# A change to a kernel

A Trainium2 kernel in raw Bass. Each change is traced through the code before it is run; then its result is given, and at the end why.

## The inputs

From the reference program:

~~~python
D_MODEL = 1024
BATCH = 1
SEQ = 512
DEPTH = 2
N_MIXERS = 3
BLOCK = 128
ROPE_THETA = 500000.0
ROPE_FRAC = 4
EPS = 1e-6
NEG_INF = -1e30
A_HEADS = 8
A_QK_DIM = 128
A_ROPE_DIM = A_QK_DIM // ROPE_FRAC
A_NOPE_DIM = A_QK_DIM - A_ROPE_DIM
A_V_DIM = 128
A_KV_RANK = 256
IDX_HEADS = 16
IDX_DIM = 64
TOPK_MAX = 256
B_HEADS = 16
B_KV_HEADS = 4
B_HEAD_DIM = 64
B_WINDOW = 128
C_HEADS = 8
C_HEAD_DIM = 128
C_BRANCHES = ((128, 1), (512, 4), (2048, 16))
MEM_LEN = 256
MEM_HEADS = 4
MEM_HEAD_DIM = 64
MEM_WIDTH = MEM_HEADS * MEM_HEAD_DIM
D_FF = 2816
CONV_WIDTH = 3
MIX_WIDTH = 1024
OUT_IN = MIX_WIDTH + MEM_WIDTH
A_SPLITS = (A_HEADS * A_QK_DIM, A_KV_RANK, A_ROPE_DIM, IDX_HEADS * IDX_DIM, IDX_DIM, IDX_HEADS, MEM_WIDTH)
B_SPLITS = (B_HEADS * B_HEAD_DIM, B_KV_HEADS * B_HEAD_DIM, B_KV_HEADS * B_HEAD_DIM, MEM_WIDTH)
C_SPLITS = (C_HEADS * C_HEAD_DIM, C_HEADS * C_HEAD_DIM, C_HEADS * C_HEAD_DIM, MEM_WIDTH)
N_A = len(range(0, DEPTH, N_MIXERS))
EXPAND = 2
def setup_inputs(seed=0):
    out = dict(first_inputs(seed))
    for name, value in second_inputs(seed + 1).items():
        if name != "x":
            out[name + "_2"] = value
    return out
def setup_inputs(seed=0):
    import zlib
    import numpy as np
    out = dict(_drawn_inputs(seed))
    spreads = {}
    factors = {'g_mem': 8.0,
     'a_kv_norm': 6.797,
     'b_sinks': 5.94,
     'f_conv_b': 2.875,
     'a_norm_2': 5.295,
     'kv_norm_2': 64.0,
     'cmp_pos_k_2': 58.858,
     'cmp_pos_v_2': 30.176,
     'b_norm_2': 64.0,
     'final_norm_2': 29.799,
     'g_ffn': 3.87}
    for name, (base, spread) in spreads.items():
        noise = np.random.default_rng([zlib.crc32(name.encode()), seed]).standard_normal(out[name].shape)
        drawn = base * np.exp(spread * noise) if base else spread * noise
        out[name] = __import__('jax').numpy.asarray(drawn.astype(out[name].dtype))
    for name, factor in factors.items():
        out[name] = (out[name] * factor).astype(out[name].dtype)
    return out
~~~

## The kernel

This version passes the check below. Parts that the changes do not touch are left out, as marked.

~~~python
import concourse.bass as bass
from concourse import mybir
from contextlib import ExitStack
P = 128
S = 512
D = 1024
DT = D // P
NB = S // P
CB = 8
CW = CB * P
MEM = 256
FT = 2816 // P
CT = 2048 // P
DOWN_CHUNKS = -(-FT // CB)
OT = 10
OUT_CHUNKS = DT * OT // CB
EPS = 1e-6
NEG = -1e30
TAKEN = -3e38
TOPK = 128
NCMP = 32
FPAD = 544
TWO_PI = 6.283185307179586
PI_HI = 6.28125
PI_LO = TWO_PI - PI_HI
# ... lines 26 to 45 stand in the diff
for _name, _count in ROPES:
    RP[_name] = _t
    _t += _count
# ... lines 49 to 53 left out
BEHIND = {"affn": "aout", "bmix": "down0", "bffn": "bout", "final1": "down1", "kv2": "cout",
# ... lines 55 to 59 left out
USED = {name: sum(dict(NORMS)[n] for n in QUEUE[:k]) for k, name in enumerate(QUEUE)}
SBASE = [sum(k for n, k in NORMS[:q] if n not in PLAIN) for q in range(len(NORMS) + 1)]
HFBASE = {"ckv": 0}
# ... lines 63 to 69 stand in the diff
    _t += _count
POOL_CHUNKS = {"mem": (CH["mem"], CH["aq"] + 2), "aq": (CH["aq"] + 2, CH["aout"] + 2), "bq": (CH["bq"] + 2, CH["bout"] + 2)}
# ... lines 72 to 74 left out
        self.name, self.tiles, self.chunks, self.dv, self.scale = name, tiles, chunks, dv, scale
# ... lines 76 to 87 left out
        hh, b, _ = self.units[u]
        return b * (P // self.dv) + hh
    def keys(self, j):
        _, b, branch = self.units[j]
# ... lines 92 to 98 left out
        self.name, self.tiles, self.dv, self.scale, self.m, self.out0 = name, tiles, 64, 64.0 ** -0.5, 8, 0
# ... lines 100 to 105 left out
        branch, b = self.steps[k]
# ... lines 107 to 112 left out
        here = {bank for bank, _ in self.turned_columns(s)}
# ... lines 114 to 118 left out
    pair = [(hh, b) for hh in range(2) for b in range(NB)]
# ... lines 120 to 127 left out
    made["nq"] = Sweep("nq", 8, tile, done)
# ... lines 129 to 134 left out
VC, NVEC = {}, 0
for _name, _count in VECS:
# ... lines 137 to 140 left out
for _name, _count in CONSTS:
# ... lines 142 to 144 left out
SHUF64 = [(i + 8) % 16 if i < 16 else i for i in range(32)]
class At:
    def __init__(self, base, i=0, per=0):
        assert per % 2 == 0
        self.v = base + i * per if per else base
        self.par = base % 2
        self.half = base // 2 + i * (per // 2) if per else base // 2
        self.args = (base, i, per)
    def __add__(self, k):
        return At(self.args[0] + k, *self.args[1:])
class Links:
    def __init__(self, eng, sem):
        self.eng, self.sem, self.n, self.shift = eng, sem, 0, 0
# ... lines 158 to 166 left out
        self.shift, self.at = i * per, self.n
# ... lines 168 to 170 left out
def build(nc, wstream, xin, memin, posin, vecin, cstin, tab2in, out):
    f32, f32r, i32 = mybir.dt.float32, mybir.dt.float32r, mybir.dt.int32
    ALU, ACT = mybir.AluOpType, mybir.ActivationFunctionType
    ds = bass.ds
    place = [-(-nc.sbuf_base // 32) * 32]
    def put(name, cols, dt=f32, at=None):
        if at is None:
            at, place[0] = place[0], place[0] + -(-4 * cols // 32) * 32
            assert place[0] <= nc.sbuf_top, (name, place[0] - nc.sbuf_top)
        return nc.alloc_sbuf_tensor_at(name, [P, cols], dt, offset=at)
# ... lines 181 to 191 stand in the diff
    s_sb, p_sb, pT = put("s_sb", 2 * S, at=sc0), put("p_sb", 2 * S, at=sc0 + 4 * KB), put("pT", 2 * S, at=sc0 + 8 * KB)
    o_sb, qraw, rtmp = put("o_sb", S, at=sc0 + 12 * KB), put("qraw", S, at=sc0 + 14 * KB), put("rtmp", S, at=sc0 + 16 * KB)
    qs, qn = put("qs", 2 * S, at=sc0 + 18 * KB), put("qn", 2 * S, at=sc0 + 22 * KB)
    vraw, ysb = put("vraw", S, at=sc0 + 26 * KB), put("ysb", S, at=sc0 + 28 * KB)
    om = put("om", S, at=sc0 + 26 * KB)
    ktmp = put("ktmp", 2 * S, at=sc0 + 4 * KB)
# ... lines 198 to 203 left out
    kvf = put("kvf", 2 * S, at=sc0 + 24 * KB)
    g0 = place[0]
    half = FT * S * 4
    place[0] += 2 * half
    g1 = g0 + half
    tab64, fac_mem = put("tab64", 2 * S), put("fac_mem", MEM)
# ... lines 210 to 217 left out
    widx = put("widx", NB * 16)
# ... lines 219 to 232 left out
    b_k, b_v = put("b_k", 8 * S, at=g0 + 20 * KB), put("b_v", NB * 256, at=g0 + 36 * KB)
    fold = [put("fold_k", 4 * FPAD, at=g0), put("fold_v", 4 * FPAD, at=g0 + 16 * FPAD)]
    win = put("win", 2 * CW, at=sc0 + 16 * KB)
# ... lines 236 to 241 stand in the diff
    gate = put("gate", NB * 48, at=g1 + 34 * KB)
    hidx, hidt = put("hidx", 2 * P, at=g1 + 36 * KB), put("hidt", 2 * P, at=g1 + 37 * KB)
    hidf = [put("hidf_k", 2 * P, at=g1 + 38 * KB), put("hidf_v", 2 * P, at=g1 + 43 * KB)]
    hid_hi, hid_lo = put("hid_hi", 4 * P, f32r, at=g1 + 39 * KB), put("hid_lo", 4 * P, f32r, at=g1 + 41 * KB)
    zsil = put("zsil", 8 * S, at=g1)
# ... lines 247 to 252 left out
    def V(name, k=0):
        return vec[:, VC[name] + k:VC[name] + k + 1]
# ... lines 255 to 263 left out
    MX, NEGM = range(2)
    def of_pass(tile, g, r, n=1):
        return tile[:, (g % 2) * 8 + r:(g % 2) * 8 + r + n]
    with ExitStack() as ctx:
        def sem(name):
            return ctx.enter_context(nc.semaphore(name))
        def bank(name):
            return ctx.enter_context(nc.psum_tensor(name, [P, 512], f32))
        pj = [bank("pj0"), bank("pj1")]
        ps = [bank("ps0"), bank("ps1")]
        pt = [bank("pt0"), bank("pt1")]
        po = [bank("po0"), bank("po1")]
# ... lines 276 to 281 left out
        chunk_used = sem("chunk_used")
        pj_free = [sem("pj_free0"), sem("pj_free1")]
# ... lines 284 to 290 left out
        kv_scaled, silu_ready, rck_ready, folded = (
            sem("kv_scaled"), sem("silu_ready"), sem("rck_ready"), sem("folded"))
# ... lines 293 to 303 left out
        step_copied, step_valued = sem("step_copied"), sem("step_valued")
        om_ready = sem("om_ready")
# ... lines 306 to 312 stand in the diff
        hid_x, hid_th, hid_f, hid_turned, hid_hi_ready, hid_ready = (
            sem(n) for n in ("hid_x", "hid_th", "hid_f", "hid_turned", "hid_hi_ready", "hid_ready"))
        gate_done = sem("gate_done")
# ... lines 316 to 323 left out
        def all_normed(eng, name):
            for m in (-2, -1):
                eng.wait_ge(*normed(name, dict(NORMS)[name] + m))
        @block.sync
        def _(sp):
# ... lines 329 to 339 left out
            with sp.Fori(1, NCHUNKS // 2) as i:
                for par in range(2):
                    c = At(par, i, 2)
                    sp.wait_ge(lo_ready, c.v + 1)
                    sp.dma_start(raw[:, par * CW:(par + 1) * CW],
                                 wstream[ds(c.v, 1), :, :].rearrange("a p c -> p (a c)")).then_inc(chunk_loaded[par], 16)
# ... lines 346 to 350 left out
        NORM = {
            "mem": (memT, MEM, "g_mem", 0, memn_hi, memn_lo), "amix": (xT, S, "g_mix", 0, h_hi, h_lo),
            "ckv": (ckv, S, "a_kv_norm", 0, c_hi, c_lo), "affn": (xT, S, "g_ffn", 0, h_hi, h_lo),
            "bmix": (xT, S, "g_mix", DT, h_hi, h_lo), "bffn": (xT, S, "g_ffn", DT, h_hi, h_lo),
# ... lines 355 to 361 stand in the diff
            eng.sem_inc(settled, 1)
        def chunks_of(j):
            def last(m):
# ... lines 365 to 400 left out
        NSA = ATT["nq"]
# ... lines 402 to 448 left out
            def split_lo(c):
                pool.wait_ge(hi_ready, c.v + 1)
                pool.wait_ge(lo_ready, c.v + 2)
                here = slice(c.par * CW, (c.par + 1) * CW)
                nc.gpsimd.tensor_tensor(w_lo[:, here], raw[:, here], w_hi[:, here].bitcast(f32),
                                        ALU.subtract).then_inc(lo_ready, 1)
# ... lines 455 to 489 left out
        def _(act):
            act.sem_inc(sq_used, 2)
            def split_hi(c):
                if isinstance(c.v, int) and c.v >= NCHUNKS:
                    return
                act.wait_ge(chunk_loaded[c.par], c.half * 16 + 16)
                act.wait_ge(chunk_used, c.v + 1)
                nc.scalar.activation(w_hi[:, c.par * CW:(c.par + 1) * CW], raw[:, c.par * CW:(c.par + 1) * CW],
                                     ACT.Copy).then_inc(hi_ready, 1)
# ... lines 499 to 509 left out
            def gained(name, i, j):
                src, n, gain, first, hi, _ = NORM[name]
                m = i * 2 + j
                scale = gg[:, sl(m, 1)] if name == "conv" else vec[:, sl(m + VC[gain] + first, 1)]
                settle(act)
                nc.scalar.activation(hi[:, sl(m * n, n)], src[:, sl(m * n, n)], ACT.Copy,
                                     scale=scale).then_inc(hhi_ready, 1)
# ... lines 517 to 528 left out
            def turn(t, c, number, dst, src, n=S, func=ACT.Copy, scale=1.0, taken=False):
                if not taken:
                    take(vraw[:, 0:n], t, c, n)
                act.wait_ge(v_turned, number + 1)
                return nc.scalar.activation(dst, src, func, scale=scale)
            def bank3(number, lo, n):
                return pt[number % 2][:, :].rearrange("p (b c) -> p b c", b=NB)[:, :, lo:lo + n]
# ... lines 536 to 811 left out
            with act.Fori(0, CT) as i:
# ... lines 813 to 817 left out
                act.wait_ge(pj_free[t.par], (t + 2).half + 2)
                nc.scalar.activation(fd[:, :], zr[:, :], ACT.Silu).then_inc(silu_ready, 1)
                split_hi(c + 5)
                act.wait_ge(pj_free[(t + 3).par], (t + 3).half + 2)
                settle(act)
                nc.scalar.activation(G_hi[:, ds(i * S, S)], fg[:, :], ACT.Copy).then_inc(g_hi_ready, 1)
# ... lines 824 to 827 left out
            def window_hi(k):
                which, part = pieces[k]
# ... lines 830 to 835 stand in the diff
                split_hi(c + 2)
                act.wait_ge(kv_scaled, k + 1)
                here = slice(t.par * S, t.par * S + S)
                for g in range(2):
                    at, rows = (2 * pair + g) * FPAD, slice(g * 64, g * 64 + 64)
# ... lines 841 to 866 stand in the diff
                        rows = slice(b * NCMP, (b + 1) * NCMP)
# ... lines 868 to 900 stand in the diff
        def _(dve):
            link = Links(dve, dve_step)
            for b in range(2):
                dve.sem_inc(pj_free[b], 1)
# ... lines 905 to 907 left out
            dve.sem_inc(roped, 1)
# ... lines 909 to 911 left out
            def split_lo(c):
                if isinstance(c.v, int) and c.v >= NCHUNKS:
                    return
                dve.wait_ge(hi_ready, c.v + 1)
                here = slice(c.par * CW, (c.par + 1) * CW)
                nc.vector.tensor_tensor(w_lo[:, here], raw[:, here], w_hi[:, here].bitcast(f32),
                                        ALU.subtract).then_inc(lo_ready, 1)
            def complete(c):
                dve.wait_ge(chunk_used, c.v + 3)
            def means(name):
                k = dict(NORMS)[name]
                blocks = NORM[name][1] // P
                if name in BEHIND:
                    dve.wait_ge(rest_used, list(BEHIND).index(name) + 1)
# ... lines 926 to 944 left out
            def lowest(name, m, j):
                src, n, gain, first, hi, lo = NORM[name]
                s = SBASE[NQ[name]] + m
                dve.wait_ge(hhi_ready, s + 1)
                scale = gg[:, sl(m, 1)] if name == "conv" else vec[:, sl(m + VC[gain] + first, 1)]
                here = sl(m * n, n)
                settle(dve)
                nc.vector.scalar_tensor_tensor(out=lo[:, here], in0=src[:, here], scalar=scale,
                                               in1=hi[:, here].bitcast(f32), op0=ALU.mult,
                                               op1=ALU.subtract).then_inc(h_ready[j], 1)
            def have_factor(name):
                dve.wait_ge(fac_ready, SPREADS.index(name) + 1)
            def scaled(name, dst, t, n=S):
                nc.vector.tensor_tensor(dst, pj[t.par][:, 0:n], fac[name][:, 0:n], ALU.mult).then_inc(pj_free[t.par], 1)
# ... lines 959 to 975 left out
            def apply(name):
# ... lines 977 to 982 left out
                dve.wait_ge(factor_ready, STATS.index(name) + 1)
# ... lines 984 to 1003 left out
                    if m:
                        low(m - 1)
# ... lines 1006 to 1025 stand in the diff
                if ph.name in ("amem", "bmem"):
                    return
                t = query_at(ph, i, j)[1]
                par = j % 2
                dst, src = qs[:, par * S:(par + 1) * S], qn[:, par * S:(par + 1) * S]
                tab, mask = {"aq": (tab128, SHUF128), "bq": (tab_b, SHUF64), "nq": (tab64, SHUF64)}[ph.name]
                if half == 0:
                    rope_start(dst, src, tab, mask, t)
                else:
                    rope_end(dst, tab).then_inc(roped, 1)
            def take_query(ph, i, j):
                c, t = query_at(ph, i, j)
                dve.wait_ge(chunk_used, c.v + 3)
# ... lines 1039 to 1158 left out
            def sweep_pass(t, p):
# ... lines 1160 to 1163 left out
                dst = om if p else o_sb
                part = nc.vector.tensor_tensor(dst[:, :].rearrange("p (r c) -> p r c", r=8),
                                               po[(t * 3 + p) % 2][:, :].rearrange("p (r c) -> p r c", r=8),
                                               c.unsqueeze(2).broadcast_to([P, 8, 64]), ALU.mult)
                if p:
                    part.then_inc(om_ready, 1)
                    dve.wait_ge(om_ready, t * 2 + p)
                    part = nc.vector.tensor_tensor(o_sb[:, :], o_sb[:, :], om[:, :], ALU.add)
                part.then_inc(o_scaled, 1)
# ... lines 1173 to 1177 left out
            def gated_lo(t):
                here = slice(t * S, (t + 1) * S)
                dve.wait_ge(out_hi, NSA.first_tile + t + 1)
# ... lines 1181 to 1187 stand in the diff
                take_query(NSA, 0, 1)
                split_lo(At(CH["nq"] + 2))
# ... lines 1190 to 1328 left out
                last = nc.vector.tensor_scalar(kidx[:, hh * S:(hh + 1) * S], ktmp[:, S:2 * S], V("half", hh), None,
                                               ALU.mult)
# ... lines 1331 to 1394 left out
            dve.wait_ge(rs_ready, STATS.index("ckv") + 1)
# ... lines 1396 to 1411 left out
            dve.wait_ge(rs_ready, STATS.index("bmix") + 1)
# ... lines 1413 to 1416 left out
            for k in range(4):
                c, t = At(CH["bfront"] + k), At(TL["bfront"] + k)
# ... lines 1419 to 1425 stand in the diff
                        dve.wait_ge(v_turned, TN["bv"] + 1)
                    scaled("bmix", vraw[:, :], t)
# ... lines 1428 to 1432 left out
            def convolved(i, o, first=False):
                for e in range(2):
# ... lines 1435 to 1439 left out
                    dve.wait_ge(pj_free[t.par], t.half + 2)
                    complete(c + 1)
                    nc.vector.tensor_tensor(fb[:, :], fa[:, :], pj[(t + 1).par][:, :],
                                            ALU.mult).then_inc(pj_free[(t + 1).par], 1)
                    if first and e == 0:
                        two_factors()
                    dve.wait_ge(pj_free[(t + 1).par], (t + 1).half + 2)
# ... lines 1447 to 1480 left out
            def take_kv(k):
                c, t = At(CH["cmp_kv"] + k), At(TL["cmp_kv"] + k)
                complete(c)
                if k >= 2:
                    dve.wait_ge(folded, k - 1)
                here = slice(t.par * S, t.par * S + S)
                nc.vector.tensor_tensor(kvf[:, here], pj[t.par][:, :], fac["kv2"][:, :], ALU.mult).then_inc(kv_scaled, 1)
                dve.wait_ge(kv_scaled, k + 1)
                dve.sem_inc(pj_free[t.par], 1)
            def window(n):
                which, part = n // 2, n % 2
# ... lines 1492 to 1496 left out
                if which:
                    dve.wait_ge(win_ready, n - 1)
                nc.vector.tensor_tensor(win[:, here].rearrange("p (l g n) -> p l g n", l=CB, g=4), tokens, positions,
                                        ALU.add).then_inc(win_summed, 1)
            def window_lo(n):
                which, part = n // 2, n % 2
                here = slice(part * CW, (part + 1) * CW)
# ... lines 1504 to 1534 stand in the diff
                dve.wait_ge(hid_f, which + 1)
            def hidden_lo(which):
                here = slice(2 * which * P, 2 * (which + 1) * P)
# ... lines 1538 to 1581 stand in the diff
        @block.tensor
        def _(pe):
            pe.sem_inc(chunk_used, 2)
# ... lines 1585 to 1589 left out
            def product(acc, w0, cpar, x, first, last):
                col = cpar * CW + w0 * P
                passes = ((w_hi, 0), (w_hi, 1), (w_lo, 0))
                for k, (w, part) in enumerate(passes):
                    mm = nc.tensor.matmul(acc, w[:, col:col + P], x[part], start=first and k == 0, stop=last and k == 2)
                return mm
            def arrived(c):
                pe.wait_ge(lo_ready, c.v + 3)
            def free(t):
                pe.wait_ge(pj_free[t.par], t.half + 1)
            def project(c, t, hi, lo, n=S, norm=None, some=range(CB)):
# ... lines 1601 to 1603 left out
                for k in some:
                    if norm:
                        pe.wait_ge(*normed(norm, k))
# ... lines 1607 to 1655 left out
            def turn(t, number, src=None, width=P, blocks=NB):
                pe.wait_ge(pj_free[t.par], t.half + 2)
                src = vraw[:, :] if src is None else src
                for b in range(blocks):
                    mm = nc.tensor.transpose(pt[number % 2][0:width, b * P:(b + 1) * P], src[:, b * width:(b + 1) * width],
                                             ident)
                mm.then_inc(v_turned, 1)
# ... lines 1663 to 1973 left out
            with pe.Fori(1, CT) as i:
                for k in range(4):
                    project(At(CH["conv"] + k, i, 4), At(TL["conv"] + k, i, 4), h_hi, h_lo)
            down("cout", 2, CT, g_ready, 2 * FT + CT + 1)
# ... lines 1978 to 2030 stand in the diff
def kernel(**inputs):
    import numpy as np
# ... lines 2033 to 2036 left out
    def cols(w, k, c0, n=P):
        b = np.zeros((P, P), f)
        b[:, 0:n] = w[k * P:(k + 1) * P, c0:c0 + n]
        return b
    def picked(w, k, index):
        return w[k * P:(k + 1) * P][:, index]
    zero = np.zeros((P, P), f)
    chunks = []
    def chunk(blocks):
        chunks.append(np.stack(list(blocks) + [zero] * (CB - len(blocks)), axis=1))
    def plain(w, c0, count, kt=CB):
        for m in range(count):
            blocks = [cols(w, k, c0 + m * P) for k in range(kt)]
            for n in range(0, kt, CB):
                chunk(blocks[n:n + CB])
    def packed(w):
        blocks = [cols(w, k, m * P) for m in range(DT) for k in range(OT)]
        for n in range(0, DT * OT, CB):
            chunk(blocks[n:n + CB])
    wa, wb, wn, wkv = a["a_w_in"][0], a["b_w_in"][0], a["b_w_in_2"][0], a["w_kv_2"]
# ... lines 2057 to 2070 left out
        chunk([picked(wa, k, order) for k in range(DT)])
    def head_keys_values(h):
        blocks = []
# ... lines 2074 to 2097 left out
    for m in range(CT):
        for part in (1, 2, 3, 0):
# ... lines 2100 to 2116 stand in the diff
    stream = np.stack(chunks).reshape(NCHUNKS, P, CW)
    def tiles(v):
# ... lines 2119 to 2125 left out
    cmp = [np.where((n < NCMP - 1) & (16 * n + 31 <= b * P + q), 0.0, NEG) for b in range(NB)]
# ... lines 2127 to 2161 left out
~~~

## The check

Each version is built for the chip and then run in the instruction-level simulator with its race detector on. The run must end, and the outputs must be finite and agree with the reference within bounds. A version can fail by a data race, a semaphore race, a deadlock, NaN or inf, wrong values, a read of memory that it has not written, or a refusal by the build. The simulator fills memory that was never written with NaN and refuses most reads of bytes that still belong to an earlier tile.

## Change 1, to the kernel above

~~~diff
--- before.py
+++ after.py
@@ -26,20 +26,26 @@
 ROUNDER = 12582912.0
 STAGES = [("afront", 2), ("idx", 8), ("ckv", 2), ("mem", 8), ("aq", 18), ("aout", OUT_CHUNKS), ("up0", 2 * FT),
           ("down0", DT * DOWN_CHUNKS), ("bfront", 4), ("bq", 8), ("bmem", 2), ("bout", OUT_CHUNKS), ("up1", 2 * FT),
-          ("down1", DT * DOWN_CHUNKS), ("conv", 4 * CT), ("cout", 2 * DT), ("cmp_kv", 4), ("cmp", 8), ("nkv_s", 4), ("cmp2", 1),
-          ("nkv_w", 4), ("gates", 1), ("nz", 8), ("nq", 8), ("nout", DT)]
+          ("down1", DT * DOWN_CHUNKS), ("conv", 4 * CT), ("cout", 2 * DT), ("cmp_kv", 4), ("shared", 26), ("nq", 8), ("nout", DT)]
 CH, NCHUNKS = {}, 0
 for _name, _count in STAGES:
     CH[_name] = NCHUNKS
     NCHUNKS += _count
 TILES = [("afront", 2), ("idx", 8), ("ckv", 2), ("mem", 8), ("aq", 26), ("aout", 8), ("up0", 2 * FT), ("down0", 8),
          ("bfront", 4), ("bq", 8), ("bmem", 2), ("bout", 8), ("up1", 2 * FT), ("down1", 8), ("conv", 4 * CT),
-         ("cout", 8), ("cmp_kv", 4), ("cmp", 2), ("nkv_s", 4), ("cmp2", 2),
-         ("nkv_w", 4), ("gates", 1), ("nz", 8), ("nq", 8), ("nout", 8)]
+         ("cout", 8), ("cmp_kv", 4), ("shared", 19), ("nq", 8), ("nout", 8)]
 TL, _t = {}, 0
 for _name, _count in TILES:
     TL[_name] = _t
     _t += _count
+SHARED = ["ks0", "vs0", "ks1", "c0", "vs1", "c1", "kw0", "c2", "vw0", "c3", "kw1", "c4", "vw1", "c5", "c6", "c7", "gates",
+          "nz0", "nz1", "cmp2", "nz2", "nz3", "nz4", "nz5", "nz6", "nz7"]
+TAKES = {"c": 0, "cmp": 2}
+SHARED_TILE, _t = {}, 0
+for _name in SHARED:
+    SHARED_TILE[_name] = TL["shared"] + _t
+    _t += TAKES.get(_name[:-1], 1)
+assert _t == dict(TILES)["shared"] and len(SHARED) == dict(STAGES)["shared"]
 ROPES = [("kidx", 1), ("idx", 8), ("aq", 8), ("bk", 2), ("bq", 8), ("nk_s", 2), ("nk_w", 2),
          ("nq", 8)]
 RP, _t = {}, 0
@@ -63,7 +69,7 @@
 SPREADS = ("amix", "mem", "affn", "bmix", "bffn", "kv2")
 RESIDUALS = {name: DT * k for k, name in enumerate(("aout", "down0", "bout", "down1", "cout", "nout"))}
 NBASE = [sum(k for n, k in NORMS[:q] if n != "final1") for q in range(len(NORMS) + 1)]
-TURNS = [("widx", 1), ("memv", 4), ("bv", 2), ("nv_s", 2), ("cmpv", 1), ("nv_w", 2), ("gates", 1)]
+TURNS = [("widx", 1), ("memv", 4), ("bv", 2), ("nv_s", 2), ("nv_w", 2), ("gates", 1), ("cmpv", 1)]
 TN, _t = {}, 0
 for _name, _count in TURNS:
     TN[_name] = _t
@@ -181,11 +187,13 @@
     xT = put("xT", DT * S)
     h_hi, h_lo = put("h_hi", DT * S, f32r), put("h_lo", DT * S, f32r)
     raw = put("raw", 2 * CW)
-    w_hi, w_lo = put("w_hi", 2 * CW, f32r), put("w_lo", 2 * CW, f32r)
+    w_both = put("w_both", 4 * CW, f32r)
+    w_hi, w_lo = w_both[:, 0:2 * CW], w_both[:, 2 * CW:4 * CW]
     KB = 1024
     mem1 = place[0]
     place[0] += 6 * KB
     mem_k1, mem_v1 = put("mem_k1", 4 * MEM, at=mem1), put("mem_v1", 2 * MEM, at=mem1 + 4 * KB)
+    k_in, k_rot, k_tmp = put("k_in", S, at=mem1), put("k_rot", S, at=mem1 + 2 * KB), put("k_tmp", S, at=mem1 + 4 * KB)
     s_third, pc = put("s_third", 2 * S, at=mem1), put("pc", 2 * P, at=mem1 + 4 * KB)
     sc0 = place[0]
     place[0] += 30 * KB
@@ -236,6 +244,7 @@
     win_hi = [put("win_k_hi", 2 * CW, f32r, at=g1), put("win_v_hi", 2 * CW, f32r, at=sc0)]
     win_lo = [put("win_k_lo", 2 * CW, f32r, at=g1 + 8 * KB), put("win_v_lo", 2 * CW, f32r, at=sc0 + 8 * KB)]
     n_k = {"slc": put("n_ks", 4 * S, at=g0 + 18 * KB), "win": put("n_kw", 4 * S, at=g1 + 18 * KB)}
+    v_in = put("v_in", S, at=g0 + 26 * KB)
     turned, slots = [pT, put("pT1", 2 * S, at=g0 + 28 * KB)], [s_sb, p_sb, s_third]
     n_v = {"slc": put("n_vs", NB * 256, at=g0 + 34 * KB), "win": put("n_vw", NB * 256, at=g0 + 38 * KB)}
     cmp_k, cmp_v = put("cmp_k", 4 * NCMP, at=g0 + 42 * KB), put("cmp_v", 4 * NB * 64, at=g1 + 26 * KB)
@@ -306,7 +315,7 @@
         o_scaled, o_turned = sem("o_scaled"), sem("o_turned")
         out_hi, out_ready = sem("out_hi"), sem("out_ready")
         y_ready = sem("y_ready")
-        roped = sem("roped")
+        roped, k_roped = sem("roped"), sem("k_roped")
         v_turned = sem("v_turned")
         act_ready, g_hi_ready, g_ready = sem("act_ready"), sem("g_hi_ready"), sem("g_ready")
         win_summed, win_hi_ready, win_ready = sem("win_summed"), sem("win_hi_ready"), sem("win_ready")
@@ -355,7 +364,9 @@
             "final1": (xT, S, "g_final", 0, None, None), "conv": (xT, S, "a_norm", 0, h_hi, h_lo),
             "kv2": (xT, S, "kv_norm", 0, h_hi, h_lo), "q2": (xT, S, "b_norm", 0, h_hi, h_lo),
             "final2": (xT, S, "final_norm", 0, None, None)}
-        HIDDEN = [po[0], ps[0]]
+        HIDDEN, COMPRESSED = [po[0], ps[0]], [ps[1], po[1]]
+        def shared_at(name):
+            return At(CH["shared"] + SHARED.index(name)), At(SHARED_TILE[name])
         def sum_banks(name):
             return {"ckv": (*ps, *po), "mem": (pt[1], po[0])}.get(name, (*ps, *pt))
         def settle(eng):
@@ -830,6 +841,31 @@
                 act.wait_ge(win_summed, k + 1)
                 nc.scalar.activation(win_hi[which][:, part * CW:(part + 1) * CW], win[:, part * CW:(part + 1) * CW],
                                      ACT.Copy).then_inc(win_hi_ready, 1)
+            def hidden_hi(which):
+                act.wait_ge(hid_turned, which + 1)
+                nc.scalar.activation(hid_hi[:, 2 * which * P:2 * (which + 1) * P], HIDDEN[which][:, 0:2 * P],
+                                     ACT.Copy).then_inc(hid_hi_ready, 1)
+            def hidden_tanh(which):
+                act.wait_ge(hid_x, which + 1)
+                nc.scalar.activation(hidt[:, :], hidt[:, :], ACT.Tanh, scale=0.7978845608028654).then_inc(hid_th, 1)
+            def spread_keys(branch, pair):
+                act.wait_ge(k_roped, (2 if branch == "win" else 0) + pair + 1)
+                for g in range(2):
+                    for hh in range(2):
+                        col = (2 * pair + g) * S
+                        last = nc.scalar.activation(n_k[branch][hh * 64:hh * 64 + 64, col:col + S],
+                                                    k_tmp[g * 64:g * 64 + 64, :], ACT.Copy)
+                last.then_inc(roped, 1)
+            def turned_values(branch, k):
+                number = TN["nv_s" if branch == "slc" else "nv_w"] + k
+                act.wait_ge(v_turned, number + 1)
+                nc.scalar.activation(n_v[branch][:, :].rearrange("p (b c) -> p b c", b=NB)[:, :, k * P:(k + 1) * P],
+                                     bank3(number, 0, P), ACT.Copy)
+            def silu_of(n):
+                t = shared_at(f"nz{n}")[1]
+                act.wait_ge(pj_free[t.par], t.half + 2)
+                nc.scalar.activation(zsil[:, n * S:(n + 1) * S], kvf[:, t.par * S:(t.par + 1) * S],
+                                     ACT.Silu).then_inc(silu_ready, 1)
             for k in range(4):
                 c, t = At(CH["cmp_kv"] + k), At(TL["cmp_kv"] + k)
                 which, pair = k // 2, k % 2
@@ -841,26 +877,55 @@
                     nc.scalar.activation(fold[which][0:64, at:at + S], kvf[rows, here], ACT.Copy)
                     last = nc.scalar.activation(fold[which][64:P, at:at + S - 1], kvf[rows, t.par * S + 1:t.par * S + S], ACT.Copy)
                 last.then_inc(folded, 1)
-                if k:
-                    window_hi(k - 1)
-            window_hi(3)
-            for which in range(2):
-                for n in range(4):
-                    split_hi(At(CH["cmp"] + 4 * which + n + 2))
-                act.wait_ge(hid_x, which + 1)
-                nc.scalar.activation(hidt[:, :], hidt[:, :], ACT.Tanh, scale=0.7978845608028654).then_inc(hid_th, 1)
-            def hidden_hi(which):
-                act.wait_ge(hid_turned, which + 1)
-                nc.scalar.activation(hid_hi[:, 2 * which * P:2 * (which + 1) * P], HIDDEN[which][:, 0:2 * P],
-                                     ACT.Copy).then_inc(hid_hi_ready, 1)
-            for s, (kn, vn, branch) in enumerate((("nk_s", "nv_s", "slc"), ("nk_w", "nv_w", "win"))):
-                if s:
-                    c, t = At(CH["cmp2"]), At(TL["cmp2"] + 1)
-                    split_hi(c + 2)
+                if k == 3:
+                    window_hi(0)
+            for name in SHARED:
+                c, t = shared_at(name)
+                split_hi(c + 2)
+                if name == "ks0":
+                    window_hi(1)
+                if name == "vs0":
+                    spread_keys("slc", 0)
+                if name == "ks1":
+                    window_hi(2)
+                if name == "c0":
+                    window_hi(3)
+                    turned_values("slc", 0)
+                if name == "vs1":
+                    spread_keys("slc", 1)
+                if name == "c2":
+                    turned_values("slc", 1)
+                if name == "vw0":
+                    spread_keys("win", 0)
+                if name == "kw1":
+                    hidden_tanh(0)
+                if name == "c4":
+                    turned_values("win", 0)
+                if name == "vw1":
+                    spread_keys("win", 1)
+                if name == "c5":
+                    hidden_hi(0)
+                if name == "c6":
+                    act.wait_ge(chunk_used, shared_at("vw1")[0].v + 3)
+                    for m in range(DT):
+                        gained("q2", m // 2, m % 2)
+                if name == "gates":
+                    turned_values("win", 1)
+                    hidden_tanh(1)
+                if name == "nz1":
+                    act.wait_ge(v_turned, TN["gates"] + 1)
+                    nc.scalar.activation(gate[:, :].rearrange("p (b c) -> p b c", b=NB), bank3(TN["gates"], 0, 48),
+                                         ACT.Sigmoid).then_inc(gate_done, 1)
+                    hidden_hi(1)
+                    silu_of(0)
+                    silu_of(1)
+                if name == "cmp2":
+                    t = t + 1
                     act.wait_ge(chunk_used, c.v + 3)
                     again = pj[t.par][:, 0:P].rearrange("p (g n) -> p g n", g=4).unsqueeze(2).broadcast_to([P, 4, NB, NCMP])
-                    nc.scalar.activation(vraw[:, :].rearrange("p (g b n) -> p g b n", g=4, b=NB), again,
+                    nc.scalar.activation(v_in[:, :].rearrange("p (g b n) -> p g b n", g=4, b=NB), again,
                                          ACT.Copy).then_inc(pj_free[t.par], 1)
+                if name == "nz3":
                     act.wait_ge(v_turned, TN["cmpv"] + 1)
                     act.wait_ge(zeroed, 3)
                     for b in range(NB):
@@ -868,33 +933,8 @@
                         here = cmp_v[rows, :].rearrange("p (g c) -> p g c", g=4)[:, :, b * 64:(b + 1) * 64]
                         nc.scalar.activation(here, pt[TN["cmpv"] % 2][rows, :].rearrange("p (g c) -> p g c", g=4)[:, :, 0:64],
                                              ACT.Copy)
-                stage = ("nkv_s", "nkv_w")[s]
-                for k in range(2):
-                    c, t = At(CH[stage] + k), At(TL[stage] + k)
-                    split_hi(c + 2)
-                    if s == 0:
-                        hidden_hi(k)
-                for k in range(2):
-                    c, t = At(CH[stage] + 2 + k), At(TL[stage] + 2 + k)
-                    split_hi(c + 2)
-                    turn(t, c, TN[vn] + k,
-                         n_v[branch][:, :].rearrange("p (b c) -> p b c", b=NB)[:, :, k * P:(k + 1) * P],
-                         bank3(TN[vn] + k, 0, P), taken=True)
-            act.wait_ge(chunk_used, CH["nkv_w"] + 3 + 3)
-            for m in range(DT):
-                gained("q2", m // 2, m % 2)
-            c, t = At(CH["gates"]), At(TL["gates"])
-            split_hi(c + 2)
-            turn(t, c, TN["gates"], gate[:, :].rearrange("p (b c) -> p b c", b=NB), bank3(TN["gates"], 0, 48),
-                 func=ACT.Sigmoid, taken=True).then_inc(gate_done, 1)
-            with act.Fori(0, 4) as i:
-                for k in range(2):
-                    c, t = At(CH["nz"] + k, i, 2), At(TL["nz"] + k, i, 2)
-                    split_hi(c + 2)
-                    act.wait_ge(pj_free[t.par], t.half + 2)
-                    settle(act)
-                    nc.scalar.activation(zsil[:, ds((i * 2 + k) * S, S)], kvf[:, t.par * S:(t.par + 1) * S],
-                                         ACT.Silu).then_inc(silu_ready, 1)
+                if name[0:2] == "nz" and int(name[2]) > 1:
+                    silu_of(int(name[2]))
             sweep()
             residual("final2", 1)
         @block.vector
@@ -1006,20 +1046,20 @@
                 if hi is not None:
                     low(k - 1)
                 all_normed(dve, name)
-            def rope(dst, src, tab, mask, t):
-                rope_start(dst, src, tab, mask, t)
-                return rope_end(dst, tab)
-            def rope_start(dst, src, tab, mask, t):
+            def rope(dst, src, tab, mask, t, other=rtmp):
+                rope_start(dst, src, tab, mask, t, other)
+                return rope_end(dst, tab, other)
+            def rope_start(dst, src, tab, mask, t, other=rtmp):
                 dve.wait_ge(pj_free[t.par], t.half + 2)
                 nc.vector.tensor_tensor(dst, src, tab[:, 0:S], ALU.mult)
-                link(nc.vector.stream_shuffle(rtmp[:, :], src, mask))
-            def rope_end(dst, tab):
-                link(nc.vector.tensor_tensor(rtmp[:, :], rtmp[:, :], tab[:, S:2 * S], ALU.mult))
-                return nc.vector.tensor_tensor(dst, dst, rtmp[:, :], ALU.add)
-            def spread_keys(dst, pair, apart=1):
+                link(nc.vector.stream_shuffle(other[:, :], src, mask))
+            def rope_end(dst, tab, other=rtmp):
+                link(nc.vector.tensor_tensor(other[:, :], other[:, :], tab[:, S:2 * S], ALU.mult))
+                return nc.vector.tensor_tensor(dst, dst, other[:, :], ALU.add)
+            def spread_keys(dst, pair):
                 for g in range(2):
                     for hh in range(2):
-                        col = ((2 * pair + g) * apart + hh * (apart - 1)) * S
+                        col = ((2 * pair + g) * 2 + hh) * S
                         last = nc.vector.tensor_copy(dst[hh * 64:hh * 64 + 64, col:col + S], ktmp[g * 64:g * 64 + 64, 0:S])
                 return last
             def query(ph, i, j, half):
@@ -1181,7 +1221,7 @@
                 nc.vector.tensor_tensor(G_lo[:, here], ysb[:, :], G_hi[:, here].bitcast(f32),
                                         ALU.subtract).then_inc(out_ready, 1)
             def sweep():
-                dve.wait_ge(silu_ready, CT + dict(STAGES)["nz"])
+                dve.wait_ge(silu_ready, CT + 8)
                 take_query(NSA, 0, 0)
                 for part in range(2):
                     query(NSA, 0, 0, part)
@@ -1419,7 +1459,7 @@
                 split_lo(c + 2)
                 if k < 2:
                     link(rope(ktmp[:, 0:S], qraw[:, :], tab_b, SHUF64, t))
-                    spread_keys(b_k, k, 2).then_inc(roped, 1)
+                    spread_keys(b_k, k).then_inc(roped, 1)
                 else:
                     complete(c)
                     if k == 3:
@@ -1504,31 +1544,16 @@
                 dve.wait_ge(win_hi_ready, n + 1)
                 nc.vector.tensor_tensor(win_lo[which][:, here], win[:, here], win_hi[which][:, here].bitcast(f32),
                                         ALU.subtract).then_inc(win_ready, 1)
-            for k in range(2):
-                split_lo(At(CH["cmp_kv"] + k + 2))
-                take_kv(k)
-            dve.wait_ge(folded, 2)
-            window(0)
-            window(1)
-            for k in range(2):
-                split_lo(At(CH["cmp_kv"] + k + 4))
-                take_kv(k + 2)
-                window_lo(k)
-            dve.wait_ge(folded, 4)
-            window(2)
-            window(3)
-            window_lo(2)
-            window_lo(3)
-            for which in range(2):
-                for n in range(4):
-                    split_lo(At(CH["cmp"] + 4 * which + n + 2))
-                c, t = At(CH["cmp"] + 4 * which + 3), At(TL["cmp"] + which)
+            def hidden_in(which):
+                c = shared_at(("c3", "c7")[which])[0]
+                bank_ = COMPRESSED[which]
                 complete(c)
-                nc.vector.tensor_copy(hidx[:, :], pj[t.par][:, 0:2 * P]).then_inc(pj_free[t.par], 1)
-                dve.wait_ge(pj_free[t.par], t.half + 2)
+                link(nc.vector.tensor_copy(hidx[:, :], bank_[:, 0:2 * P]))
+                link(nc.vector.tensor_tensor(hidx[:, :], hidx[:, :], bank_[:, 2 * P:4 * P], ALU.add))
                 link(nc.vector.tensor_tensor(hidt[:, :], hidx[:, :], hidx[:, :], ALU.mult))
                 link(nc.vector.tensor_scalar(hidt[:, :], hidt[:, :], 0.044715, 1.0, ALU.mult, ALU.add))
                 nc.vector.tensor_tensor(hidt[:, :], hidt[:, :], hidx[:, :], ALU.mult).then_inc(hid_x, 1)
+            def hidden_out(which):
                 dve.wait_ge(hid_th, which + 1)
                 link(nc.vector.tensor_scalar(hidt[:, :], hidt[:, :], 0.5, 0.5, ALU.mult, ALU.add))
                 nc.vector.tensor_tensor(hidf[which][:, :], hidt[:, :], hidx[:, :], ALU.mult).then_inc(hid_f, 1)
@@ -1538,44 +1563,66 @@
                 dve.wait_ge(hid_hi_ready, which + 1)
                 nc.vector.tensor_tensor(hid_lo[:, here], HIDDEN[which][:, 0:2 * P], hid_hi[:, here].bitcast(f32),
                                         ALU.subtract).then_inc(hid_ready, 1)
+            def key_tile(c, t, number):
+                complete(c)
+                scaled("kv2", k_in[:, :], t)
+                dve.wait_ge(roped, RP["nk_s"] + 1 + number)
+                rope(k_tmp[:, :], k_in[:, :], tab64, SHUF64, t, k_rot).then_inc(k_roped, 1)
+                dve.wait_ge(k_roped, number + 1)
+            def value_tile(c, t, number):
+                complete(c)
+                dve.wait_ge(v_turned, number)
+                scaled("kv2", v_in[:, :], t)
+            for k in range(4):
+                split_lo(At(CH["cmp_kv"] + k + 2))
+                take_kv(k)
+                if k >= 2:
+                    dve.wait_ge(folded, 2)
+                    window(k - 2)
             dve.wait_ge(ld["tab2"], 16)
-            for s, (kn, branch) in enumerate((("nk_s", "slc"), ("nk_w", "win"))):
-                if s:
-                    c, t = At(CH["cmp2"]), At(TL["cmp2"])
-                    split_lo(c + 2)
+            for name in SHARED:
+                c, t = shared_at(name)
+                split_lo(c + 2)
+                if name in ("ks0", "ks1", "kw0", "kw1"):
+                    key_tile(c, t, ("ks0", "ks1", "kw0", "kw1").index(name))
+                if name in ("vs0", "vs1", "vw0", "vw1", "gates"):
+                    value_tile(c, t, TN["nv_s"] + ("vs0", "vs1", "vw0", "vw1", "gates").index(name))
+                if name == "ks0":
+                    window_lo(0)
+                if name == "vs0":
+                    window_lo(1)
+                    dve.wait_ge(folded, 4)
+                    window(2)
+                if name == "ks1":
+                    window(3)
+                if name == "vs1":
+                    window_lo(2)
+                if name == "c1":
+                    window_lo(3)
+                if name in ("c3", "c7"):
+                    hidden_in(("c3", "c7").index(name))
+                if name in ("c4", "gates"):
+                    hidden_out(("c4", "gates").index(name))
+                if name == "c6":
+                    hidden_lo(0)
+                    for m in range(DT):
+                        lowest("q2", m, m % 2)
+                if name == "nz1":
+                    hidden_lo(1)
+                if name == "cmp2":
                     complete(c)
                     nc.vector.tensor_copy(cmp_k[:, :], pj[t.par][:, 0:P]).then_inc(pj_free[t.par], 1)
-                stage = ("nkv_s", "nkv_w")[s]
-                for k in range(4):
-                    c, t = At(CH[stage] + k), At(TL[stage] + k)
-                    split_lo(c + 2)
+                if name[0:2] == "nz":
+                    n = int(name[2])
                     complete(c)
-                    if k < 2:
-                        scaled("kv2", qraw[:, :], t)
-                        link(rope(ktmp[:, 0:S], qraw[:, :], tab64, SHUF64, t))
-                        spread_keys(n_k[branch], k).then_inc(roped, 1)
-                        if s == 0:
-                            hidden_lo(k)
-                    else:
-                        dve.wait_ge(v_turned, TN["nv_w" if s else "nv_s"] + k - 2)
-                        scaled("kv2", vraw[:, :], t)
-            for m in range(DT):
-                lowest("q2", m, m % 2)
-            split_lo(At(CH["gates"] + 2))
-            c, t = At(CH["gates"]), At(TL["gates"])
-            complete(c)
-            dve.wait_ge(v_turned, TN["gates"])
-            scaled("kv2", vraw[:, :], t)
-            dve.wait_ge(gate_done, 1)
-            early = gate[:, 0:16]
-            link(nc.vector.tensor_scalar(early, early, V("rowvalid"), None, ALU.mult))
-            with dve.Fori(0, 4) as i:
-                for k in range(2):
-                    c, t = At(CH["nz"] + k, i, 2), At(TL["nz"] + k, i, 2)
-                    split_lo(c + 2)
-                    complete(c)
-                    dve.wait_ge(silu_ready, i * 2 + (k + CT - 1))
+                    if n >= 2:
+                        dve.wait_ge(silu_ready, CT + n - 1)
                     scaled("kv2", kvf[:, t.par * S:(t.par + 1) * S], t)
+                if name == "nz3":
+                    dve.wait_ge(gate_done, 1)
+                    early = gate[:, 0:16]
+                    link(nc.vector.tensor_scalar(early, early, V("rowvalid"), None, ALU.mult))
+            dve.wait_ge(roped, RP["nk_s"] + 1 + 4)
             sweep()
             residual("nout", 1)
             norm("final2")
@@ -1978,53 +2025,55 @@
             first_two("cmp_kv", "kv2")
             for k in range(2, 4):
                 project(At(CH["cmp_kv"] + k), At(TL["cmp_kv"] + k), h_hi, h_lo)
-            for which in range(2):
-                t = At(TL["cmp"] + which)
-                free(t)
-                for n in range(4):
-                    c = At(CH["cmp"] + 4 * which + n)
-                    arrived(c)
-                    pe.wait_ge(win_ready, 2 * which + n // 2 + 1)
-                    for step in range(4):
-                        l = 4 * n + step
-                        here = slice(l * P, (l + 1) * P)
-                        cols = slice(c.par * CW + 2 * step * P, c.par * CW + 2 * (step + 1) * P)
-                        for k, (x, w) in enumerate(((win_hi, w_hi), (win_hi, w_lo), (win_lo, w_hi))):
-                            mm = nc.tensor.matmul(pj[t.par][:, 0:2 * P], x[which][:, here], w[:, cols],
-                                                  start=l == 0 and k == 0, stop=l == 15 and k == 2)
-                    mm.then_inc(chunk_used, 1)
+            def compressed(name):
+                c, (which, n) = shared_at(name)[0], divmod(int(name[1]), 4)
+                bank_ = COMPRESSED[which]
+                arrived(c)
+                pe.wait_ge(win_ready, 2 * which + n // 2 + 1)
+                for step in range(4):
+                    l = 4 * n + step
+                    here = slice(l * P, (l + 1) * P)
+                    at = c.par * CW + 2 * step * P
+                    both = w_both[:, :].rearrange("p (a c) -> p a c", a=2)[:, :, at:at + 2 * P]
+                    nc.tensor.matmul(bank_[:, :].rearrange("p (a c) -> p a c", a=2), win_hi[which][:, here], both,
+                                     start=l == 0, stop=False)
+                    mm = nc.tensor.matmul(bank_[:, 0:2 * P], win_lo[which][:, here], w_hi[:, at:at + 2 * P],
+                                          start=False, stop=l == 15)
+                mm.then_inc(chunk_used, 1)
             def turn_hidden(which):
                 pe.wait_ge(hid_f, which + 1)
                 for m in range(2):
                     mm = nc.tensor.transpose(HIDDEN[which][:, m * P:(m + 1) * P], hidf[which][:, m * P:(m + 1) * P], ident)
                 mm.then_inc(hid_turned, 1)
-            def kv_tiles(stage, vn):
-                for k in range(4):
-                    c, t = At(CH[stage] + k), At(TL[stage] + k)
-                    project(c, t, h_hi, h_lo)
-                    if stage == "nkv_s" and k < 2:
-                        turn_hidden(k)
-                    if k == 3:
-                        turn(At(TL[stage] + 2), TN[vn])
-                turn(At(TL[stage] + 3), TN[vn] + 1)
-            kv_tiles("nkv_s", "nv_s")
-            c = At(CH["cmp2"])
-            arrived(c)
-            for which in range(2):
-                t = At(TL["cmp2"] + which)
-                free(t)
-                pe.wait_ge(hid_ready, which + 1)
-                for m in range(2):
-                    here = slice((2 * which + m) * P, (2 * which + m + 1) * P)
-                    mm = product(pj[t.par][:, 0:P], 2 * which + m, c.par, (hid_hi[:, here], hid_lo[:, here]), m == 0, m == 1)
-            mm.then_inc(chunk_used, 1)
-            turn(At(TL["cmp2"] + 1), TN["cmpv"])
-            kv_tiles("nkv_w", "nv_w")
-            project(At(CH["gates"]), At(TL["gates"]), h_hi, h_lo, norm="q2")
-            turn(At(TL["gates"]), TN["gates"])
-            with pe.Fori(0, 4) as i:
-                for k in range(2):
-                    project(At(CH["nz"] + k, i, 2), At(TL["nz"] + k, i, 2), h_hi, h_lo)
+            def compressed_out(c):
+                arrived(c)
+                for which in range(2):
+                    t = At(SHARED_TILE["cmp2"] + which)
+                    free(t)
+                    pe.wait_ge(hid_ready, which + 1)
+                    for m in range(2):
+                        here = slice((2 * which + m) * P, (2 * which + m + 1) * P)
+                        mm = product(pj[t.par][:, 0:P], 2 * which + m, c.par, (hid_hi[:, here], hid_lo[:, here]), m == 0, m == 1)
+                mm.then_inc(chunk_used, 1)
+            turned_behind = {"ks1": ("vs0", TN["nv_s"]), "kw0": ("vs1", TN["nv_s"] + 1), "kw1": ("vw0", TN["nv_w"]),
+                             "c6": ("vw1", TN["nv_w"] + 1), "nz0": ("gates", TN["gates"])}
+            for name in SHARED:
+                c, t = shared_at(name)
+                if name[:-1] == "c":
+                    compressed(name)
+                elif name == "cmp2":
+                    compressed_out(c)
+                else:
+                    project(c, t, h_hi, h_lo, norm="q2" if name == "gates" else None)
+                if name in turned_behind:
+                    of, number = turned_behind[name]
+                    turn(shared_at(of)[1], number, src=v_in[:, :])
+                if name == "c4":
+                    turn_hidden(0)
+                if name == "nz0":
+                    turn_hidden(1)
+                if name == "nz2":
+                    turn(At(SHARED_TILE["cmp2"] + 1), TN["cmpv"], src=v_in[:, :])
             sweep()
             down("nout", 1, DT, out_ready, ATT["nq"].first_tile + 8 + 1)
             norm("final2")
@@ -2100,17 +2149,22 @@
             plain(a["a_w_in_2"][0], part * CT * P + m * P, 1)
     plain(a["a_w_out_2"][0], 0, DT, CT)
     plain(wkv, 0, 4)
-    for which in ("k", "v"):
-        blocks = [cols(a[f"cmp_w1_{which}_2"], k, m * P) for k in range(16) for m in range(2)]
-        for n in range(0, 32, CB):
-            chunk(blocks[n:n + CB])
-    plain(wkv, 2 * 256, 4)
     w2k, w2v = a["cmp_w2_k_2"], a["cmp_w2_v_2"]
-    chunk([np.concatenate([w2k[k * P:(k + 1) * P]] * 2, 1) for k in range(2)] + [cols(w2v, k, 0, 64) for k in range(2)])
-    plain(wkv, 4 * 256, 4)
     branchwise = 1024 + np.arange(48).reshape(16, 3).T.reshape(-1)
-    chunk([np.concatenate([picked(wn, k, branchwise), np.zeros((P, P - 48), f)], 1) for k in range(DT)])
-    plain(wn, 1072, 8)
+    for name in SHARED:
+        kind, n = name[:-1], name[-1]
+        if kind in ("ks", "vs", "kw", "vw"):
+            plain(wkv, ("ks", "vs", "kw", "vw").index(kind) * 256 + 512 + int(n) * P, 1)
+        elif kind == "c":
+            which, part = divmod(int(n), 4)
+            w1 = a[f"cmp_w1_{'kv'[which]}_2"]
+            chunk([cols(w1, 4 * part + k, m * P) for k in range(4) for m in range(2)])
+        elif kind == "nz":
+            plain(wn, 1072 + int(n) * P, 1)
+        elif name == "cmp2":
+            chunk([np.concatenate([w2k[k * P:(k + 1) * P]] * 2, 1) for k in range(2)] + [cols(w2v, k, 0, 64) for k in range(2)])
+        else:
+            chunk([np.concatenate([picked(wn, k, branchwise), np.zeros((P, P - 48), f)], 1) for k in range(DT)])
     plain(wn, 0, 8)
     plain(a["b_w_out_2"][0], 0, DT)
     assert len(chunks) == NCHUNKS, (len(chunks), NCHUNKS)
~~~

### Trace

1. The hunks, in order.
- STAGES, TILES, SHARED: 26 shared chunks (8+4+1+4+1+8) and 19 shared tiles, formerly 21.
- TURNS: `cmpv` moves last.
- `w_both` holds `w_hi` and `w_lo`; `k_in`, `k_rot`, `k_tmp` lie on `mem1`; `v_in` lies at g0+26 KB.
- New semaphore `k_roped`; `COMPRESSED = [ps[1], po[1]]`.
- ScalarE: key spreading, turned values, silu and `gained("q2")` are interleaved in one loop.
- VectorE: `rope` takes `other`; new `hidden_in`, `key_tile`, `value_tile`; windows are reordered.
- TensorE: `compressed` writes 512 columns through `both`; turns lag behind their tiles.
- Host: chunks follow SHARED.

2. Counts. `"cmp2"[:-1]` is "cmp" (2 tiles) and c0..c7 take none. The 17 other names take one each: 17+2 = 19, so the assert holds. Dropping two tiles keeps the parity of later tiles. Offsets: ks0 0, vs0 1, ks1 2, vs1 3, kw0 4, vw0 5, kw1 6, vw1 7, gates 8, nz0 9, nz1 10, cmp2 11 and 12, nz2 13, up to nz7 18. Turn numbers with N = TN["nv_s"] = 7: vs 7 and 8, vw 9 and 10, gates 11, cmpv 12.

3. Space. `w_both` equals the two old tensors. `v_in` spans g0+26..28 KB, after `n_ks` (18..26) and before `pT1` (28). `fold_v` ends at 32·544 = 17408 bytes, below 18 KB. No overlap arises there.

4. `q2` overwriting `h_hi`. ScalarE at c6 waits `chunk_used >= vw1+3`, so every projection up to vw1 has completed. c5, c6 and c7 read only `win_*` and weights. `lowest` waits `hhi_ready`, and gates waits `normed("q2")`. Gates and nz already followed `q2` and were scaled by "kv2". This closes.

5. Keys. With R = RP["nk_s"], `roped` stands at R+1 before ks0 because of the initial `sem_inc(roped, 1)`. `key_tile` number n waits `roped >= R+1+n`, which is spread n−1 finished reading `k_tmp`. ScalarE's `spread_keys` waits `k_roped >= n+1`. `rope_start` waits `pj_free` for `k_in`, and `dve.wait_ge(k_roped, number + 1)` fences the next write of `k_in`. `k_rot` is linked after the shuffle. Positions: spreads come at vs0, vs1, vw0, vw1, each after its key tile (ks0, ks1, kw0, kw1) and before the next one. The copies start at partitions 0 or 64, as the `fold` copies on ScalarE do. The final wait `R+1+4` covers all four spreads before `s_third` reuses `mem1`.

6. `v_in` against the transposes. `value_tile` number m waits `v_turned >= m`, which is turn m−1 complete. vs1 (8) needs turn 7, issued after ks1. vw0 (9) needs turn 8, after kw0. vw1 (10) needs turn 9, after kw1. Gates (11) needs turn 10, after c6. Each precedes the chunk in TensorE's order, so `complete(c)` already implies issue. ScalarE's cmp2 write of `v_in` follows its own `wait_ge(v_turned, TN["gates"] + 1)` at nz1. Turn 12 waits `pj_free` of tile 12, which that copy increments.

7. Are the `pt` banks read before they are rewritten? `turned_values` increments nothing; order comes through a later increment, `split_hi`, then `split_lo`, then `arrived`.
- Turn 7 (pt1) is read at c0 after `split_hi(c0+2)`. Turn 9 rewrites pt1 after kw1 (index 10). `arrived(kw1)` needs `hi_ready` from `split_hi(kw1)`, issued at index 8, later than the read at index 3.
- Turn 8 (pt0) is read at c2 (index 7). Turn 10 comes after c6 (index 14), whose split is issued at index 12.
- Turn 9 is read at c4 (11). Turn 11 comes after nz0 (17), split at 15.
- Turn 10 is read at gates (16). Turn 12 comes after nz2 (20), split at 18.

Each chain passes through a later ScalarE instruction's completion. The Trainium skill, PSUM page, states that the ScalarE queue is strict FIFO; it does not say outright that completion follows. The removed `turn` copies into `n_v` also carried no increment and relied on the same kind of chain, so this is a residual risk and no new kind.

8. Windows. `window(0)` at k=2 waits `folded >= 2`. `win` spans sc0+16..24 KB and `kvf` starts at sc0+24 KB. `window_hi(0)` comes at k=3 and `window_hi(1)` at ks0. `window(2)` at vs0 waits `win_ready >= 1` and `folded >= 4`; `window(3)` at ks1 waits `win_ready >= 2`, given at vs0. Is there a cycle? ScalarE at ks1 needs `window(2)`, issued at VectorE's vs0, which needs `split_hi(vs0+2)`, earlier on ScalarE. ScalarE at c0 needs `window(3)` from ks1. c0 (index 3) needs `win_ready >= 1`, c2 needs 2, c4 needs 3 (`window_lo(2)` at vs1), c6 needs 4 (at c1). All are earlier.

9. `compressed`. `both` is [128, 2, 256] with a step of 2048 elements within the partition; the output is 512 fp32, one bank. `start=l == 0` clears the bank once, and the second matmul adds `win_lo·w_hi` into columns 0:256. `hidden_in` sums the halves, giving the old three terms; each instruction has one PSUM input. `free(t)` is gone, since ps[1] and po[1] are each used once here. The latest earlier reader of ps[1] is VectorE's `maximum`, on `ps[par]`, which precedes `win_ready` on the same engine. The lines of `maximum` that read it are left out.

10. Hidden chain. `hidden_in(0)` at c3 (9), tanh at kw1 (10), `hidden_out(0)` at c4 (11), `turn_hidden(0)` after c4, `hidden_hi(0)` at c5, `hidden_lo(0)` at c6. Does TensorE block on `hid_f`? VectorE at c4 does `split_lo(c5)`, needing `split_hi(c5)` at ScalarE's c4, which waits `chunk_used >= c5+1`, meaning c4 (c5−2) complete. That precedes the turn, so no cycle forms. ScalarE at c5 does `split_hi(c7)`, needing c5 complete, after the turn. Second pass: `hidden_in(1)` at c7 rewrites `hidx`, `hidt` after `wait_ge(hid_f, 1)`. ScalarE at gates splits nz1, needing gates complete, then tanh; VectorE at gates runs `hidden_out(1)`; the turn follows nz0. `hid_hi` and `hid_lo` (g1+39..43 KB) are untouched by `zsil` (g1..16 KB).

11. `zsil` against `win_k_hi/lo` (g1..16 KB). `silu_of(0)` waits on nz0's tile, after c3's matmuls completed. Closed through `complete(c)`.

12. `kvf` slots by `t.par`. TL["shared"] parity p: nz0 uses offset 9, nz1 10, nz2 13, nz3 14, still alternating. n=2 waits `silu_ready >= CT+1`, silu 0 done, same slot; n=7 waits CT+6, silu 5. nz0 and nz1 have no wait: the `fold` reads are covered by `folded >= 4`. The `settle(act)` went with the loop registers. ScalarE at nz1 waits VectorE's nz1 tile, which needs only `split_hi(nz1+2)` and nz1 complete; `hidden_lo(1)` precedes it on VectorE and needs `hidden_hi(1)`, which precedes the silus on ScalarE. No cycle.

13. `pj` banks at cmp2. Tile 11 is read by VectorE and tile 12 by ScalarE, in different banks, each incrementing its `pj_free`. nz2 (13) waits on tile 11, nz3 on tile 12. ScalarE reads pt0 at nz3 after `v_turned >= 13`; it splits nz5 first, needing nz3 complete, which follows the turn. `gate` is scaled at nz3 after `gate_done`.

14. Host. `plain(wkv, index*256 + 512 + n*P, 1)` gives 512, 768, 1024, 1280, matching the old columns. The c blocks are ordered k then m, matching `2 * step * P`.

15. Weighing. No certain fault appears. The riskiest new access is TensorE's rewrite of `pt` after `turned_values`, closed by `arrived(c)` through a later `split_hi`; next is the three-dimensional f32r operand `both`, on whose acceptance the Trainium skill does not say more than the 512-column limit, which holds. The forecast is a pass.

Verdict before the run: it passes the check (chance of passing: 72 in 100).

### Result

The version passed the check. It also gave the right result on a Trainium2 chip.

## Why change 1 passed

A near version read memory that it had not written, or went out of bounds:

~~~text
RuntimeError: Attempt to read data for sbuf tensor w_both_55 (id: 12) accessed memory that's potentially conflicting with
  - w_hi_53 (line 186, 
~~~

From that version to this one:

~~~diff
--- before.py
+++ after.py
@@ -188,7 +188,6 @@
     h_hi, h_lo = put("h_hi", DT * S, f32r), put("h_lo", DT * S, f32r)
     raw = put("raw", 2 * CW)
-    w0 = place[0]
-    w_hi, w_lo = put("w_hi", 2 * CW, f32r), put("w_lo", 2 * CW, f32r)
-    w_both = put("w_both", 4 * CW, f32r, at=w0)
+    w_both = put("w_both", 4 * CW, f32r)
+    w_hi, w_lo = w_both[:, 0:2 * CW], w_both[:, 2 * CW:4 * CW]
     KB = 1024
     mem1 = place[0]
@@ -2038,5 +2037,5 @@
                     both = w_both[:, :].rearrange("p (a c) -> p a c", a=2)[:, :, at:at + 2 * P]
                     nc.tensor.matmul(bank_[:, :].rearrange("p (a c) -> p a c", a=2), win_hi[which][:, here], both,
-                                     start=l == 0, stop=l == 15)
+                                     start=l == 0, stop=False)
                     mm = nc.tensor.matmul(bank_[:, 0:2 * P], win_lo[which][:, here], w_hi[:, at:at + 2 * P],
                                           start=False, stop=l == 15)
~~~

The exposed place is the new operand `both`, which reads the high and low weights in one access pattern, `w_both[:, :].rearrange("p (a c) -> p a c", a=2)`. It is read under the name `w_both`, while both `split_hi` and `split_lo` write through `w_hi` and `w_lo`. The passing version keeps these one tensor: `w_hi, w_lo = w_both[:, 0:2 * CW], w_both[:, 2 * CW:4 * CW]`. Every write of the splits is then a write of `w_both`, and `arrived(c)` orders it before the matmul.

The near version allocated `w_hi` and `w_lo` as tensors of their own and laid `w_both` over them with `at=w0`. No printed line writes under the name `w_both` there, so its bytes belong to the other two tensors. The message names that pair: a read of `w_both_55` "potentially conflicting with" `w_hi_53`. The diff also changes the first matmul's `stop` from `l == 15` to `False`; the message does not concern that flag, and whether it mattered is not shown. The refused instruction is not named; it is likely the first matmul of `compressed`, the one printed reader of `w_both`.

The rule comes from the check and the message: the simulator refuses most reads of bytes that still belong to an earlier tile. No run of the near version on a chip is shown. The old `put` lines for `w_hi`, `w_lo` were safe before because each was read under its own name.

The trace in hindsight. The forecast was right. The trace did not test the allocation lines that separate this version from the failing one, nor the `stop` flag of the first matmul: step 1 notes "`w_both` holds `w_hi` and `w_lo`", step 3 counts its size and step 9 checks the shape of `both`, but none asks under which name those bytes are written. Steps 4 to 13 close the ordering risks. Step 9 rested on left-out lines for earlier readers of ps[1], and step 7 on completion following ScalarE queue order. The result settles that the build accepts the three-dimensional f32r operand and that the race detector accepts the `pt` chains of step 7.

To carry over. When a change adds a wider tensor so that one instruction can read two buffers at once, check that the writers' names are slices of that tensor and not separate allocations at the same offset.
